# A change to a kernel

A Trainium2 kernel in raw Bass. Each change is traced through the code before it is run; then its result is given, and at the end why.

## The inputs

From the reference program:

~~~python
D_MODEL = 2048
BATCH = 1
SEQ = 256
DEPTH = 2
MIX_WIDTH = 2048
CONV_WIDTH = 1024
CONV_KERNEL = 31
MOBA_HEADS = 8
MOBA_HEAD_DIM = 128
MOBA_WIDTH = MOBA_HEADS * MOBA_HEAD_DIM
MOBA_BLOCK = 256
MOBA_TOPK = 3
MOBA_QCHUNK = 32
EVEN_IN = 3 * CONV_WIDTH + 4 * MOBA_WIDTH
DSA_HEADS = 16
DSA_HEAD_DIM = 128
DSA_WIDTH = DSA_HEADS * DSA_HEAD_DIM
Q_LORA = 512
KV_LORA = 256
IDX_HEADS = 16
IDX_DIM = 64
DSA_TOPK_MAX = 256
DSA_QCHUNK = 128
ODD_IN = Q_LORA + KV_LORA + IDX_DIM + IDX_HEADS + DSA_WIDTH
N_EVEN = (DEPTH + 1) // 2
N_ODD = DEPTH // 2
EPS = 1e-6
CHUNK = 64
N_MIXERS = 3
DA_HEAD_DIM = 128
DA_HEADS = D_MODEL // (2 * DA_HEAD_DIM)
DA_VALUE_DIM = 2 * DA_HEAD_DIM
Q_BLOCK = 128
S5_GROUP = 16
S5_GROUPS = D_MODEL // S5_GROUP
S5_STATE = 64
S5_DT_MIN = 0.001
S5_DT_MAX = 0.1
RET_QK_DIM = 256
RET_HEADS = D_MODEL // RET_QK_DIM
RET_V_DIM = 2 * RET_QK_DIM
ROPE_BASE = 10000.0
D_FF = 4 * D_MODEL
N_A = (DEPTH + N_MIXERS - 1) // N_MIXERS
N_C = DEPTH // N_MIXERS
def setup_inputs(seed=0):
    out = dict(first_inputs(seed))
    for name, value in second_inputs(seed + 1).items():
        if name != "x":
            out[name + "_2"] = value
    return out
def setup_inputs(seed=0):
    import zlib
    import numpy as np
    out = dict(_drawn_inputs(seed))
    spreads = {}
    factors = {'even_norm': 6.215,
     'even_b_glu': 7.424,
     'even_b_dw': 4.061,
     'even_conv_ln_g': 6.694,
     'even_conv_ln_b': 7.648,
     'even_b_pw': 4.753,
     'odd_norm': 3.673,
     'odd_q_norm': 5.036,
     'odd_kv_norm': 8.0,
     'odd_ik_ln_g': 5.045,
     'odd_ik_ln_b': 5.931,
     'norm_mlp_2': 2.677,
     'norm_final_2': 7.773,
     'a_subln_2': 3.842,
     'b_a_re_2': 64.0,
     'b_a_im_2': 35.128,
     'b_log_dt_2': 40.256,
     'b_b_re_2': 49.576,
     'b_b_im_2': 49.48,
     'b_c_re_2': 50.024,
     'b_c_im_2': 48.88}
    for name, (base, spread) in spreads.items():
        noise = np.random.default_rng([zlib.crc32(name.encode()), seed]).standard_normal(out[name].shape)
        drawn = base * np.exp(spread * noise) if base else spread * noise
        out[name] = jnp.asarray(drawn.astype(out[name].dtype))
    for name, factor in factors.items():
        out[name] = (out[name] * factor).astype(out[name].dtype)
    return out
~~~

## The kernel

This version passes the check below. Parts that the changes do not touch are left out, as marked.

~~~python
from contextlib import ExitStack
import itertools
import math
import numpy as np
import concourse.bass as bass
from concourse import mybir
ALU = mybir.AluOpType
ACT = mybir.ActivationFunctionType
AX = mybir.AxisListType
F32 = mybir.dt.float32
F32R = mybir.dt.float32r
I32 = mybir.dt.int32
# ... lines 13 to 34 left out
    def up(self, key, by=1):
        self.n += by
        self.at[key] = self.n
        return self.sem, by
# ... lines 39 to 46 left out
def build_program(nc, t):
    top = ExitStack()
    signals = []
    def sb(name, shape, dt=F32, ctx=top):
        return ctx.enter_context(nc.sbuf_tensor(name, shape, dt))
    def sig(name):
        signals.append(Signal(top.enter_context(nc.semaphore(f"s_{name}"))))
        return signals[-1]
# ... lines 55 to 60 left out
    WT = [sb("WT1", [128, 2, 4, 128], ctx=ctx)]
# ... lines 62 to 68 left out
    RD = [sb("RD2", [128, 2, 4, 160], ctx=ctx)]
# ... lines 70 to 74 left out
    A1h = sb("A1h", [128, 16, 256], F32R, ctx)
    A1l = sb("A1l", [128, 16, 256], F32R, ctx)
    ctx.close()
    HT = sb("HT", [128, 16, 256])
    US = sb("US", [128, 64, 64])
    CV = sb("CV", [128, 640])
    CID = sb("CID", [128, 256])
# ... lines 82 to 85 left out
    G = [top.enter_context(nc.psum_tensor(f"G{i}", [128, 512], F32)) for i in range(4)]
    TB = [top.enter_context(nc.psum_tensor(f"T{i}", [128, 512], F32)) for i in range(4)]
    PARITY = CV[:, NCOLS:NCOLS + 2]
    IDENT = CID[:, 0:128]
# ... lines 90 to 170 left out
    VAR5 = sb("VAR5", [128, 3072], ctx=ctxs)
    TCF, TSF = (t.rearrange("p a b -> p (a b)") for t in (TC[:, :, :], TS[:, :, :]))
    BR = [TCF[:, 1024 * i:1024 * i + 1024] for i in range(2)]
    T1, T2 = (TCF[:, 2048 + 512 * i:2560 + 512 * i].rearrange("p (a b) -> p a b", b=16) for i in range(2))
# ... lines 175 to 180 left out
    CDQ = [VAR5[:, 512 * i:512 * i + 512].rearrange("p (a b) -> p a b", b=128) for i in range(2)]
    CTM = [VAR5[:, 1024 + 512 * i:1536 + 512 * i].rearrange("p (a b) -> p a b", b=32) for i in range(2)]
    CTD = [VAR5[:, 2048 + 256 * i:2304 + 256 * i].rearrange("p (a b) -> p a b", b=16) for i in range(2)]
    MG, YG = ([VAR5[:, 512 * n + 256 * i:512 * n + 256 * i + 256] for i in range(2)] for n in (2, 3))
# ... lines 185 to 191 stand in the diff
    HPI = NS[:, 20:21]
    WT = [LAM[:, :, :, :].rearrange("p a b c -> p (a b c)").rearrange("p (a b c) -> p a b c", a=2, b=4)] + WT
# ... lines 194 to 200 stand in the diff
        RE = [sb(f"RE{i}{j}", [128, 512], ctx=ctx) for j in range(2)]
        SQ = [sb(f"SQ{i}{j}", [128, 512], ctx=ctx) for j in range(2)]
        B.append((sb(f"Bh{i}1", [128, 8, 256], F32R, ctx), sb(f"Bl{i}1", [128, 8, 256], F32R, ctx)))
# ... lines 204 to 208 left out
    WB = [sb(f"WB{i}", [128, 2, 4, 128], ctx=ctx) for i in range(2)]
    FD = [sb(f"FD{i}", [128, 4, 128], ctx=ctx) for i in range(2)]
    RD = [sb(f"RD{i}", [128, 2, 4, 160], ctx=ctx) for i in range(2)] + RD + [sb("RD3", [128, 2, 4, 160], ctx=ctx)]
    ZZ = [sb(f"ZZ{i}", [128, 2, 256], ctx=ctx) for i in range(2)]
    XX = [sb(f"XX{i}", [128, 2, 2, 256], ctx=ctx) for i in range(2)]
# ... lines 214 to 230 left out
    def weights(tag, w, K, n0, N=512, fm=False, first=0, steps=0, split=True):
# ... lines 232 to 234 left out
        bank = next(turn) if split else 2
        G_of[tag] = G[bank:bank + 2]
# ... lines 237 to 285 left out
    for i in range(4):
        weights(f"gl{i}", t["b_w_glu_2"][0], 2048, 512 * i, steps=1)
# ... lines 288 to 316 left out
    n_h = sig("n_h")
# ... lines 318 to 347 left out
    t_arg = sig("t_arg")
    t_tab = sig("t_tab")
    w_back = [sig(f"w_back{i}") for i in range(2)]
# ... lines 351 to 358 stand in the diff
    k_back = [sig(f"k_back{i}") for i in range(2)]
    mg = sig("mg")
    wt_t, wt_c = sig("wt_t"), sig("wt_c")
# ... lines 362 to 367 left out
    x_sum = sig("x_sum")
    fd_mm = sig("fd_mm")
    y_mm = sig("y_mm")
    gelu = sig("gelu")
    g_hi = sig("g_hi")
    g_low = sig("g_low")
# ... lines 374 to 381 stand in the diff
        return v.rearrange("p (k j) -> p j k", j=4)
    def block_bank(a):
        return G[a] if a < 2 else TB[2 + a % 2]
    def whole_bank(tag, i):
        return w_read[last_half(tag)] if i else bank0[tag]
    def x_ready(tag):
        return (x_up if tag[:2] == "gg" else ev_d)[tag, 1]
    def taken(tag, i):
        if tag == "s5_y":
            return gelu[14 + i]
        if tag == "s5_w":
            return wt_c[15]
        return ev_a[tag, i] if (tag, i) in ev_a.at else ev_d[tag, i]
    FIRST = [("turn", p) for p in range(2, 8)]
    STATS = [("turn", p) for p in range(4, 8)] + [("sq", 0), ("sq", 1), ("sq", 2), ("sq", 3), ("scale", 0), None, None,
                                                  ("rows", 0), ("gate", 0)]
# ... lines 398 to 417 left out
    def pe(e):
# ... lines 419 to 423 left out
        def beside(steps):
            side[0] = itertools.chain(side[0], steps)
# ... lines 426 to 428 left out
        def mm(out, lhsT, rhs, start, stop):
            return e.matmul(out, lhsT, rhs, start=start, stop=stop, skip_group_check=True)
        def gemm(tag, Ah, Al, ready=None, soon=None, at=2):
            kts, N, fm, order = SHAPE[tag]
            B, pair = G_of[tag], G.index(G_of[tag][0]) // 2
# ... lines 434 to 438 left out
            for h in range(kts // 2):
                n = next(half)
                e.wait_ge(*w_lo[n])
                for j in range(2):
                    kt = order[h // 2] + 2 * (h % 2) + j
                    if ready is not None:
                        ready(kt)
# ... lines 446 to 448 left out
                    if fm:
                        for s in range(4):
                            o = B[s // 2][:, 256 * (s % 2):256 * (s % 2) + 256]
                            ws = slice(128 * s, 128 * s + 128)
                            if fresh[0]:
                                fresh[0] = False
                                mm(o[:, 0:128], hi[:, ws], Ah[:, kt, 0:128], begin, False)
                                mm(o[:, 128:256], hi[:, ws], Ah[:, kt, 128:256], False, False)
                            else:
                                mm(o, hi[:, ws], Ah[:, kt, :], begin and s % 2 == 0, False)
                            mm(o, hi[:, ws], Al[:, kt, :], False, False)
                            m = mm(o, lo[:, ws], Ah[:, kt, :], False, end)
                            if end and s == 1:
                                m.then_inc(*bank0.up(tag))
                    else:
                        for i in range(2):
                            o = B[i][:, 0:N]
                            tk = slice(128 * i, 128 * i + 128)
                            mm(o, Ah[:, kt, tk], hi, begin, False)
                            mm(o, Ah[:, kt, tk], lo, False, False)
                            m = mm(o, Al[:, kt, tk], hi, False, end)
# ... lines 470 to 477 left out
        def gemm_by_tokens(tag, Ah, Al):
            N, B, pair = SHAPE[tag][1], G_of[tag], G.index(G_of[tag][0]) // 2
# ... lines 480 to 483 left out
            for i in range(2):
                o, tk = B[i][:, 0:N], slice(128 * i, 128 * i + 128)
                for kt in range(2 * RS):
                    n, j = ns[kt // 2], kt % 2
# ... lines 488 to 490 left out
                    mm(o, Ah[:, kt, tk], hi, kt == 0, False)
                    mm(o, Ah[:, kt, tk], lo, False, False)
                    m = mm(o, Al[:, kt, tk], hi, False, kt == 2 * RS - 1)
# ... lines 494 to 497 left out
        def norm_turn(ph, p):
            T = TB[2 + p % 2]
            if p >= 2:
                e.wait_ge(*(n_h if ph == "s" else n_l)[ph, p - 2])
# ... lines 502 to 517 left out
        def turn_p(T, p, key):
# ... lines 519 to 521 left out
            e.transpose(T[:, 256:384], p[:, 256:384], IDENT).then_inc(*p_t.up(key))
# ... lines 523 to 537 left out
        def a_ready(ph):
            def ready(kt):
                if kt % 2 == 0:
                    e.wait_ge(*n_l[ph, kt // 2])
# ... lines 542 to 551 left out
        def heads_e():
            for steps in HEADS_E:
                for what, h in steps:
# ... lines 555 to 565 left out
                    elif what == "mean":
                        e.wait_ge(*a_step["quads_y"])
                        mm(TB[1][:, 0:256], ONES, QS, True, True).then_inc(*t_mm.up(("ln", what)))
# ... lines 569 to 576 left out
                    elif what == "scores":
# ... lines 578 to 584 left out
                        mm(T[:, 128:384], QTe[:, h, 128:256], KTe[:, h, :], True, True).then_inc(*s_mm.up(("e", h)))
# ... lines 586 to 589 left out
                    elif what == "pv":
# ... lines 591 to 597 left out
                        mm(T[:, 128:256], Ve[:, 1, 128 * h:128 * h + 128], pT[:, 256:384], False, True).then_inc(
# ... lines 599 to 606 left out
        def pw_ready(kt):
            if kt % 2 == 0:
                e.wait_ge(*o_l["pw", kt // 2])
        def eo_ready(kt):
            if kt % 2 == 0:
                e.wait_ge(*(o_l["e", kt - 8 + 1] if kt >= 8 else o_l["ya", kt // 2]))
# ... lines 613 to 644 left out
        def q_ready(kt):
            if kt % 2 == 0:
                e.wait_ge(*o_l["cq", kt // 2])
# ... lines 648 to 652 left out
        def index_o():
            for h in range(16):
# ... lines 655 to 663 left out
                mm(T[:, 128:384], q[:, 128:256], k, True, True).then_inc(*s_mm.up(("ix", h)))
# ... lines 665 to 669 left out
        def round_o(heads):
            if "scores" in heads:
# ... lines 672 to 677 left out
                mm(T[:, 128:384], QTo[:, h, 128:256], k, True, True).then_inc(*s_mm.up(("o", h)))
# ... lines 679 to 691 left out
            if "keys" in heads:
# ... lines 693 to 698 left out
                mm(T[:, 0:256], w[:, 1, :], CKT[:, 1, :], False, True).then_inc(*k_mm.up(h))
# ... lines 700 to 704 left out
            if "pv" in heads:
# ... lines 706 to 712 left out
                mm(T[:, 128:256], V[:, 1, :], pT[:, 256:384], False, True).then_inc(*pv_mm.up(("o", h)))
# ... lines 714 to 742 left out
        for i in range(4):
            if i == 1:
                e.wait_ge(*k_c[15])
            gemm(f"oo{i}", A2ho, A2lo, None if i else (lambda kt: e.wait_ge(*o_l["o", kt])))
            beside(norm_block("a", i, f"oo{i}"))
        finish()
        def rescale():
            for what, k in (s or ("", 0) for s in RESCALE):
                if what == "exps":
                    e.wait_ge(*d_step["dots"])
                    mm(TB[2][:, 0:2], ONES, L[:, 0:2], True, True).then_inc(*t_mm.up("lam"))
# ... lines 754 to 758 left out
        def scores_a(i):
            Q, K = Qb[i % 2], Kb[i % 2]
            for h in (2 * i, 2 * i + 1):
                for u in range(2):
# ... lines 763 to 769 left out
                    mm(TB[u][:, 128:384], Q[:, c, 128:256], K[:, c, :], True, True).then_inc(*s_mm.up(("a", h, u)))
                    yield
        def outputs_a(i):
# ... lines 773 to 780 left out
            for h in hs:
# ... lines 782 to 788 left out
                mm(T[:, 0:256], pT[:, 0:128], v0, True, False)
                mm(T[:, 256:512], pT[:, 128:256], v0, False, False)
                mm(T[:, 256:512], pT[:, 256:384], v1, False, True).then_inc(*pv_mm.up(("a", h)))
                yield
            for h in hs:
                T = TB[h % 2]
                e.wait_ge(*o_d["a", h])
                for j in range(2):
                    for k in range(2):
                        m = e.transpose(T[:, 256 * j + 128 * k:256 * j + 128 * k + 128],
                                        OA[h % 2][:, k, 128 * j:128 * j + 128], IDENT)
# ... lines 800 to 803 left out
        for i in range(4):
            gemm(f"aq{i}", A1h, A1l, None if i else a_ready("a"))
            gemm(f"ak{i}", A1h, A1l)
            finish()
            beside(scores_a(i))
            gemm(f"av{i}", A1h, A1l)
            finish()
            beside(outputs_a(i))
        def ao_ready(kt):
            if kt % 2 == 0:
                e.wait_ge(*o_l["a", kt // 2])
# ... lines 815 to 818 left out
        def mlp(l, Ah, Al, ph, last=None):
            Bh, Bl = MLP[l][0:2]
            for s in range(9):
# ... lines 822 to 824 left out
                if s > 0:
                    o = (s - 1) % 2
                    for i in range(4):
# ... lines 828 to 830 left out
                        gemm(f"m{l}d{s - 1}{i}", Bh[o], Bl[o],
                             None if i else (lambda kt, s=s: kt % 2 or e.wait_ge(*m_l[l, s - 1, kt // 2])))
# ... lines 833 to 837 left out
        def turn_c():
            for n in range(C_STEPS[3] + 1):
                if n in C_STEPS:
# ... lines 841 to 844 left out
                    for i in range(2):
                        for c in range(4):
                            m = e.transpose(TB[2 + i][:, 128 * c:128 * c + 128], CDQ[i][:, c, :], IDENT)
# ... lines 848 to 850 left out
        def turn_w(a):
# ... lines 852 to 857 left out
            for i in range(2):
                for m in range(4):
                    tk = e.transpose(G[2 + i][:, 128 * m:128 * m + 128], WB[a % 2][:, i, m, :], IDENT)
            tk.then_inc(*wt_t.up(a))
        def within(a):
            T, W, R = block_bank(a), WB[a % 2], RD[a % 4]
# ... lines 864 to 867 left out
            else:
                e.wait_ge(*(n_h["s", 4 + a] if a < 4 else f_c[a - 2]))
            if a == 0:
                e.wait_ge(*eye["d"])
            for i in range(2):
                for m in range(4):
                    mm(T[32 * m:32 * m + 32, 0:128], W[:, i, m, 96:128], R[:, i, m, 0:128], i == 0, False)
            for m in range(4):
                tk = mm(T[32 * m:32 * m + 32, 0:32], IDENT[:, 32 * m:32 * m + 32], DD[:, a, :], False, True)
            tk.then_inc(*f_mm.up(a))
        def drive(a):
# ... lines 879 to 883 left out
            for i in range(2):
                for m in range(4):
                    tk = mm(T[:, 256 * i + 64 * m:256 * i + 64 * m + 64], WT[a % 2][:, i, m, :], US[:, 4 * a + m, :],
                            True, True)
            tk.then_inc(*b_mm.up(a))
        def feed(a):
# ... lines 890 to 905 stand in the diff
        beside(turn_c())
        mlp(0, A1h, A1l, "s", first_blocks)
        turn_w(0)
        rows("s", TB[1])
        turn_w(1)
        for a in range(16):
            drive(a)
# ... lines 913 to 928 stand in the diff
        mlp(1, A3h, A3l, None)
    def act(e):
        half, split, limit, side = itertools.count(), [0], [BEFORE_GL], [iter(())]
# ... lines 932 to 934 left out
        def beside(steps):
            side[0] = itertools.chain(side[0], steps)
# ... lines 937 to 939 left out
        def fn(out, in_, func, scale=1.0, bias=0.0):
            return e.activation(out, in_, func, scale=scale, bias=bias)
        def copy(out, in_, scale=1.0):
            return e.activation(out, in_, ACT.Copy, scale=scale, bias=0.0)
        def summed(out, in_, func, total, bias=0.0):
            return e.activation(out, in_, func, scale=1.0, bias=bias, accum_out=total)
        def split_next():
# ... lines 947 to 949 left out
            N = chunks[c][1][1]
# ... lines 951 to 954 left out
            copy(WH[:, n % RS, 0:2 * N], RAW[:, c % NR, h * 2 * N:(h + 1) * 2 * N]).then_inc(*w_hi.up(n))
        def gemm(tag, soon=None):
            for h in range(SHAPE[tag][0] // 2):
                n = next(half)
                while split[0] < min(n + RS, limit[0]):
                    split_next()
                if soon is not None and h == 2:
                    soon()
                step(STEPS[tag])
        def norm_high(ph, p, Ah, gains):
            T = pairs(TB[2 + p % 2][:, :])
            e.wait_ge(*n_t[ph, p])
            if ph == "s":
                for j in range(2):
                    a = copy(Ah[:, 2 * p + j, :].rearrange("p (j k) -> p j k", j=4),
                             T[:, j, :].rearrange("p (k j) -> p j k", j=4), gains(2 * p + j))
                a.then_inc(*n_h.up((ph, p)))
                return
            copy(Ah[:, 2 * p, :], T[:, 0, :], gains(2 * p))
            copy(Ah[:, 2 * p + 1, :], T[:, 1, :], gains(2 * p + 1)).then_inc(*n_h.up((ph, p)))
# ... lines 975 to 991 left out
        def root(tmp, m, key):
            e.wait_ge(*d_step[key, "mean"])
            fn(tmp, m, ACT.Sqrt).then_inc(*a_step.up((key, "root")))
# ... lines 995 to 1000 left out
        def high(hi, src, *ready):
            for w in ready:
                e.wait_ge(*w)
            return copy(hi, src)
        def take_fm(tag, dst, c0):
            for i in range(2):
                e.wait_ge(*whole_bank(tag, i))
                copy(dst[:, c0 + 2 * i:c0 + 2 * i + 2, :], pairs(G_of[tag][i][:, :])).then_inc(*ev_a.up((tag, i)))
        def take_tm(tag, dst, n0, ready):
            for i in range(2):
# ... lines 1011 to 1013 left out
                copy(dst[:, i, n0:n0 + 512], G_of[tag][i][:, :], RC[i]).then_inc(*ev_a.up((tag, i)))
        def silu_fm(tag, dst, c0):
            for i in range(2):
                o = dst[:, c0 + 2 * i:c0 + 2 * i + 2, :]
                e.wait_ge(*ev_d[tag, i])
                fn(o, o, ACT.Silu).then_inc(*act2.up((tag, i)))
        e.dma_start(IDENT, t["consts"][:, 0:128]).then_inc(*c_id.up("c", 16))
# ... lines 1021 to 1024 left out
        for p in range(4):
            norm_high("e", p, A1h, even_gain)
# ... lines 1027 to 1030 left out
        def gate(nb):
            for i in range(2):
                e.wait_ge(*ev_d[f"gt{nb}", i])
                for j in range(2):
                    s = 2 * i + j
                    a = fn(SG[:, s, :], SG[:, s, :], ACT.Sigmoid, bias=col("b_glu", 8 + 4 * nb + s))
# ... lines 1037 to 1061 left out
        def heads_e():
            for steps in HEADS_E:
                for what, h in steps:
                    if what in ("quads_y", "quads_sq"):
# ... lines 1066 to 1068 left out
                        copy(QS, TB[0][:, 0:256]).then_inc(*a_step.up(what))
                    elif what == "center":
                        e.wait_ge(*d_step["center", h])
                        fn(GA[:, h:h + 4, :], Y[:, h:h + 4, :], ACT.Square).then_inc(*a_step.up(("ln", h)))
                    elif what == "var":
                        root(LNV[1], LNV[0], "ln")
                    elif what == "silu":
                        e.wait_ge(*d_step["ln_out", h // 4 * 4])
                        fn(Y[:, h, :], Y[:, h, :], ACT.Silu, col("ln_g", h), col("ln_b", h)).then_inc(
# ... lines 1078 to 1080 left out
                    elif what == "split":
                        for k in (h, h + 2):
# ... lines 1083 to 1085 left out
                            copy(PWh[:, k:k + 2, :], Y[:, k:k + 2, :]).then_inc(*o_h.up(("pw", k // 2)))
                    elif what == "scores":
                        exps(SC[:, h % 2, :], 8 + 8 * (h % 2), ("e", h))
                    elif what == "turn":
# ... lines 1090 to 1092 left out
                        copy(SC[:, 2 + h % 2, :], TB[2][:, 0:384]).then_inc(*p_c.up(("e", h)))
                    elif what == "pv":
                        e.wait_ge(*o_d["e", h])
                        copy(A2he[:, 8 + h, :], BG[:, h, :]).then_inc(*o_h.up(("e", h)))
# ... lines 1097 to 1105 left out
        for nb in range(2):
            gemm(f"pw{nb}")
            for i in range(2):
                c = 4 * nb + 2 * i
                e.wait_ge(*ev_d[f"pw{nb}", i])
                copy(A2he[:, c:c + 2, :], GA[:, c:c + 2, :]).then_inc(*o_h.up(("ya", c // 2)))
# ... lines 1112 to 1119 left out
        for i in range(2):
# ... lines 1121 to 1126 left out
            copy(IW[:, i, :], T[:, 320:336], NS[:, 16 + i:17 + i]).then_inc(*ev_a.up(("ckv", i)))
# ... lines 1128 to 1134 left out
        def prep_o():
            for what in PREP_O:
# ... lines 1137 to 1156 left out
                elif what == "turn_ckv":
                    e.wait_ge(*t_mm["ckv"])
                    copy(CKT[:, :, :], pairs(TB[2][:, :])).then_inc(*a_step.up("ckt"))
                elif what == "turn_ik":
                    e.wait_ge(*t_mm["ik"])
                    fn(IKT, TB[3][:, 0:256], ACT.Identity, col("ik_g"), col("ik_b")).then_inc(*a_step.up("ik"))
# ... lines 1163 to 1173 left out
        def round_o(heads):
            if "weights" in heads:
# ... lines 1176 to 1181 left out
                copy(UKT[h % 2], G[1][:, 0:256].rearrange("p (a b) -> p a b", b=128)).then_inc(*uk_c.up(h))
            if "keys" in heads:
# ... lines 1184 to 1187 left out
                copy(KTo[h % 2], G[0][:, 0:256]).then_inc(*k_c.up(h))
            if "turn" in heads:
# ... lines 1190 to 1193 left out
                copy(PT[h % 2], TB[1][:, 0:384]).then_inc(*p_c.up(("o", h)))
# ... lines 1195 to 1197 left out
            if "pv" in heads:
                h = heads["pv"]
                e.wait_ge(*o_d["o", h])
                copy(A2ho[:, h, :], GT[:, h, :]).then_inc(*o_h.up(("o", h)))
            if "values" in heads:
# ... lines 1203 to 1206 left out
                copy(VO[h % 2], TB[2][:, 0:256].rearrange("p (a b) -> p a b", b=128)).then_inc(*v_c.up(h))
# ... lines 1208 to 1235 left out
        def rescale():
            for what, k in (s or ("", 0) for s in RESCALE):
                if what == "sq":
                    squares("a2", k, d_step["x", k])
                elif what == "exps":
                    e.wait_ge(*t_mm["lam"])
                    fn(L[:, 2:4], TB[2][:, 0:2], ACT.Exp).then_inc(*a_step.up("lam"))
# ... lines 1243 to 1250 left out
        def outputs_a(i):
# ... lines 1252 to 1254 left out
            for h in hs:
# ... lines 1256 to 1258 left out
                copy(PTa[h % 2][:, :], TB[2][:, 0:384]).then_inc(*p_c.up(("a", h)))
                yield
            for h in hs:
# ... lines 1262 to 1265 left out
                copy(O[:, :, :], pairs(TB[3][:, :])).then_inc(*a_step.up(("oa", h)))
# ... lines 1267 to 1270 left out
            for h in hs:
                e.wait_ge(*o_t["a", h])
                for j in range(2):
                    a = copy(A2ha[:, 2 * h + j, :], TB[h % 2][:, 256 * j:256 * j + 256], SUBG[:, j:j + 1])
# ... lines 1275 to 1290 left out
        for i in range(4):
            gemm(f"ao{i}")
            beside(norm_block("m0", i, f"ao{i}", A1h, mlp_gain(0)))
        finish()
        root(NS[:, 10:12], NS[:, 8:10], "m0")
        def mlp(l, ph, Ah, gains, last=None):
            Bh, Bl, RE, SQ = MLP[l]
            for s in range(9):
                if s < 8:
                    for nb in range(2):
                        tag = f"m{l}u{s}{nb}"
                        gemm(tag)
                        for i in range(2):
# ... lines 1304 to 1307 left out
                            fn(pairs(RE[i][:, :]), pairs(G_of[tag][i][:, :]), ACT.Relu).then_inc(*m_relu.up((tag, i)))
# ... lines 1309 to 1311 left out
                            copy(Bh[s % 2][:, k:k + 2, :], pairs(SQ[i][:, :])).then_inc(*m_h.up((l, s, k // 2)))
# ... lines 1313 to 1318 left out
        def params():
            for n in range(T_STEPS[3] + 1):
                if n == 30:
                    e.wait_ge(*d_step["fq"])
                    fn(aw[4], aw[3], ACT.Sin)
                    fn(aw[5], aw[3], ACT.Sin, 0.5).then_inc(*a_step.up("sin"))
                if n - 8 in C_STEPS:
# ... lines 1326 to 1329 left out
                    for i in range(2):
                        T = TB[2 + i][:, :].rearrange("p (a b) -> p a b", b=32)
                        copy(CTM[i], T)
                        copy(CTD[i][0:64], T[0:64, :, 0:16])
                        a = copy(CTD[i][64:128], T[64:128, :, 16:32])
# ... lines 1335 to 1338 left out
        def tables(q):
# ... lines 1340 to 1347 left out
            fn(v, k, ACT.Abs).then_inc(*t_tab.up((q, 2)))
# ... lines 1349 to 1352 left out
            fn(k, k, ACT.Sin, 2 * math.pi * (1 - 2e-7))
            yield
            fn(v, v, ACT.Sin, -2 * math.pi, HPI).then_inc(*t_tab.up((q, 3)))
        def turned(a):
# ... lines 1357 to 1359 left out
            for i in range(2):
                c = copy(WT[a % 2][:, i, :, :], G[2 + i][:, :].rearrange("p (a b) -> p a b", b=128))
            c.then_inc(*wt_c.up(a))
        def within(a):
# ... lines 1364 to 1366 left out
            copy(KD[a % 2], block_bank(a)[:, 0:128]).then_inc(*f_c.up(a))
        def decay(a):
            if a >= 2:
                e.wait_ge(*scan[a - 2])
            for m in range(4):
                d = copy(MG[a % 2][:, 64 * m:64 * m + 64], KEEP[:, :], M4[:, 4 * a + m:4 * a + m + 1])
            d.then_inc(*mg.up(a))
# ... lines 1374 to 1384 stand in the diff
            within(0)
        beside(params())
        mlp(0, "s", HT, lambda k: col("norm_mix", 16 + k), first_matrices)
# ... lines 1388 to 1392 left out
        for a in range(16):
            if a < 15:
                decay(a + 1)
            if a >= 2:
                gelu_of(a - 2)
            if 1 <= a < 15:
                turned(a + 1)
                within(a + 1)
            if a == 12:
# ... lines 1402 to 1421 stand in the diff
            yield
        beside(last_tiles())
        for b in range(4):
            gemm(f"gl{b}")
            if b == 0:
                e.dma_start(GR2[:, :], t["final2_row"]).then_inc(*c_row2.up("c", 16))
            for i in range(2):
                e.wait_ge(*whole_bank(f"gl{b}", i))
                if b:
                    e.wait_ge(*x_up[f"gg{b - 1}", i])
                copy(VL[i][:, :], G_of[f"gl{b}"][i][:, :]).then_inc(*ev_a.up((f"gl{b}", i)))
            gemm(f"gg{b}")
            for i in range(2):
                e.wait_ge(*whole_bank(f"gg{b}", i))
                fn(SGt[i][:, :], G_of[f"gg{b}"][i][:, :], ACT.Sigmoid).then_inc(*ev_a.up((f"gg{b}", i)))
# ... lines 1437 to 1440 left out
        for i in range(2):
# ... lines 1442 to 1445 left out
            fn(NS[:, 10 + i:11 + i], NS[:, 8 + i:9 + i], ACT.Sqrt).then_inc(*a_step.up((("f", i), "root")))
            e.wait_ge(*d_step["f", "r", i])
            for k in (0, 1):
                xs = X[:, i, 512 * k:512 * k + 512]
                e.wait_ge(*gain[k, i])
                copy(xs, xs, RC[i]).then_inc(*fin_a.up((k, i)))
    def dve(e):
# ... lines 1453 to 1456 left out
        def beside(steps):
            side[0] = itertools.chain(side[0], steps)
# ... lines 1459 to 1461 left out
        def tt(out, a, b, op):
            return e.tensor_tensor(out, a, b, op)
# ... lines 1464 to 1472 left out
        def split_next():
# ... lines 1474 to 1476 left out
            N = chunks[c][1][1]
            hi = WH[:, n % RS, 0:2 * N].bitcast(F32)
            e.wait_ge(*w_hi[n])
            tt(WL[:, n % RS, 0:2 * N], RAW[:, c % NR, h * 2 * N:(h + 1) * 2 * N], hi, ALU.subtract).then_inc(*w_lo.up(n))
        def gemm(tag, soon=None):
            for h in range(SHAPE[tag][0] // 2):
                n = next(half)
                while split[0] < min(n + RS, limit[0]):
                    split_next()
                if soon is not None and h == 2:
                    soon()
                step(STEPS[tag])
        def norm_low(ph, p, Ah, Al, gains):
            T = pairs(TB[2 + p % 2][:, :])
            e.wait_ge(*n_h[ph, p])
            for j in range(2):
                k = 2 * p + j
                d = stt(Al[:, k, :], T[:, j, :], gains(k), Ah[:, k, :].bitcast(F32), ALU.mult, ALU.subtract)
# ... lines 1495 to 1517 left out
        def rows_diagonal(ph):
            for i in range(2):
                d = ts(DG[:, 128 * i:128 * i + 128], IDENT, NS[:, 12 + i:13 + i], None, ALU.mult)
# ... lines 1521 to 1917 left out
        def mlp(l, ph, Ah, Al, gains, after=None):
# ... lines 1919 to 1966 left out
        def s5_params():
# ... lines 1968 to 2004 left out
            then(tt(cim, cim, t1, ALU.subtract))
# ... lines 2006 to 2010 left out
            for i, (p, q, op) in enumerate(((B0, B1, ALU.subtract), (B1, B0, ALU.add))):
                for h in range(2):
                    hs = slice(32 * h, 32 * h + 32)
# ... lines 2014 to 2026 left out
            for n, (x, y) in ((2, (1, 1)), (3, (2, 1)), (4, (2, 2))):
                then(tt(t1, pw[x][1], pw[y][1], ALU.mult))
                then(tt(pw[n][0], pw[x][0], pw[y][0], ALU.mult))
                then(tt(pw[n][0], pw[n][0], t1, ALU.subtract))
# ... lines 2031 to 2048 left out
            return v[:, 4 * a:4 * a + 4, :].rearrange("p a b -> p (a b)").unsqueeze(1).to_broadcast([128, 2, 256])
        def chain(a):
            n, B, W, Zz = a % 2, pairs(TB[a % 2][:, :]), XX[a % 2][:, 0, :, :], ZZ[a % 2]
            e.wait_ge(*b_mm[a])
# ... lines 2053 to 2060 stand in the diff
            tt(W[:, 0, :], W[:, 0, :], Zz[:, 1, :], ALU.add).then_inc(*b_sum.up(a))
            e.wait_ge(*b_sum[a])
            e.wait_ge(*mg[a])
            for i in range(2):
                d = e.tensor_tensor_scan(Zz[:, i, :], MG[n], W[:, i, :], 0.0, ALU.mult, ALU.add)
            d.then_inc(*scan.up(a))
            e.wait_ge(*scan[a])
            tt(XX[n][:, 0, :, :], Zz[:, :, :], rot(TC, a), ALU.mult)
# ... lines 2069 to 2076 stand in the diff
        e.wait_ge(*r_mm["s"])
        for j in range(4):
            d = e.tensor_copy(RBS[32 * j:32 * j + 32, :], TB[1][32 * j:32 * j + 32, j:256:4])
        d.then_inc(*d_step.up("rbs"))
        for a in range(16):
            chain(a)
# ... lines 2083 to 2099 stand in the diff
            yield
        beside(last_tiles())
        for b in range(4):
            gemm(f"gl{b}")
# ... lines 2104 to 2137 left out
    def pool(e):
# ... lines 2139 to 2152 left out
        def tt(out, a, b, op):
            return e.tensor_tensor(out, a, b, op)
# ... lines 2155 to 2163 left out
        def sums(out, ops):
            for g in range(2):
                ps, cs = slice(64 * g, 64 * g + 64), slice(16 * g, 16 * g + 16)
                for i in range(2):
                    d = tt(out[ps, i, :, :].rearrange("p a (b c) -> p a b c", c=32)[:, :, :, cs],
                           TP[2 * i][ps], TP[2 * i + 1][ps], ops[i])
# ... lines 2170 to 2183 left out
        for a in range(16):
            m = slice(4 * a, 4 * a + 4)
# ... lines 2186 to 2190 left out
            sums(STW, (ALU.subtract, ALU.add)).then_inc(*p_gen.up(("w", a)))
# ... lines 2192 to 2201 left out
        for a in range(16):
            q, m = a // 4, slice(4 * (a % 4), 4 * (a % 4) + 4)
# ... lines 2204 to 2216 left out
            sums(STR[:, :, :, 32:160], (ALU.add, ALU.subtract)).then_inc(*p_gen.up(("r", a)))
            e.wait_ge(*p_gen["r", a])
            e.dma_start(SPR[a], STR).then_inc(*sp_r.up(a, 16))
        for m in range(4):
            if m:
                e.wait_ge(*eye[m - 1])
                tt(EYE, EYE, IDENT[:, 32 * m:32 * m + 32], ALU.add).then_inc(*eye.up(m))
            else:
                e.tensor_copy(EYE, IDENT[:, 0:32]).then_inc(*eye.up(m))
# ... lines 2226 to 2231 left out
        for q in range(4):
            m = slice(16 * q, 16 * q + 16)
            tt(TC[:, m, :], iota.unsqueeze(1).to_broadcast([128, 16, 64]),
               FQ[:, m].unsqueeze(2).to_broadcast([128, 16, 64]), ALU.mult).then_inc(*t_arg.up((q, 0)))
        for q in range(4):
            m = slice(16 * q, 16 * q + 16)
            e.wait_ge(*t_tab[q, 1])
            tt(TS[:, m, :], TC[:, m, :], TS[:, m, :], ALU.subtract).then_inc(*t_arg.up((q, 1)))
        e.wait_ge(*w_read[last_half("m0d63")])
        e.wait_ge(*m_l[0, 7, 3])
        for i in range(2):
            e.memset(FD[i][:, :, :], 0.0).then_inc(*zeros.up("fd"))
        def inputs(a):
# ... lines 2245 to 2259 stand in the diff
                old = c - NR
                e.wait_ge(*w_lo[half_of[old, 1]])
            e.dma_start(raw_view(c), chunks[c][0]).then_inc(*w_in[c % NR].up(c, 16))
# ... lines 2263 to 2282 left out
        def readout_matrices(a):
            if a >= 4:
                e.wait_ge(*y_mm[a - 4])
# ... lines 2286 to 2288 left out
            e.dma_start(RD[a % 4][:, :, :, :], SPR[a]).then_inc(*r_back[a % 4].up(a, 16))
        def stacks(b):
            e.wait_ge(*n_h["s", 2 * b + 1])
            e.dma_start(HD[b], HT[:, 4 * b:4 * b + 4, :]).then_inc(*h_out[b].up("c", 16))
            e.wait_ge(*h_out[b]["c"])
            v = HD[b].rearrange("(m c) a (j k) -> j c a m k", c=32, k=64)
            for j in range(4):
                e.dma_start(US[32 * j:32 * j + 32, 16 * b:16 * b + 16, :].rearrange("p (a m) k -> p a m k", m=4),
                            v[j]).then_inc(*stack[b].up(j, 16))
# ... lines 2298 to 2300 left out
        def blocks_placed(a):
# ... lines 2302 to 2304 left out
            else:
                e.wait_ge(*zeros["fd"])
            v = KR[a].rearrange("(m c) x -> c m x", c=32)
# ... lines 2308 to 2323 stand in the diff
                drive_matrices(a)
                readout_matrices(a)
            stacks(0)
            stacks(1)
# ... lines 2328 to 2357 stand in the diff
            if c == first_chunk["oo1"]:
                latent_weights(1)
            if c == first_chunk["gl0"]:
                s5()
            if not 0 <= c - first_chunk["gl0"] <= 4:
                load(c)
        ov = t["out"][0].rearrange("(i p) n -> p i n", p=128)
        for i in range(2):
            for n, (b, waits) in enumerate((((0, 2), (fin_a[0, i], fin_a[1, i])), ((2, 4), (fin_d[2, i],)))):
                for w in waits:
                    e.wait_ge(*w)
                cs = slice(512 * b[0], 512 * b[1])
# ... lines 2370 to 2407 left out
def kernel(**inputs):
# ... lines 2409 to 2439 left out
    t = {n: nc.dram_tensor(f"in_{n}", v.shape, _mybir.dt.from_np(v.dtype), kind="ExternalInput").ap()
         for n, v in arrays.items()}
    t["out"] = nc.dram_tensor("out_0", (1, 256, 2048), _mybir.dt.from_np(_np.dtype("float32")), kind="ExternalOutput").ap()
# ... lines 2443 to 2445 left out
~~~

## The check

Each version is built for the chip and then run in the instruction-level simulator with its race detector on. The run must end, and the outputs must be finite and agree with the reference within bounds. A version can fail by a data race, a semaphore race, a deadlock, NaN or inf, wrong values, a read of memory that it has not written, or a refusal by the build. The simulator fills memory that was never written with NaN and refuses most reads of bytes that still belong to an earlier tile.

## Change 1, to the kernel above

~~~diff
--- before.py
+++ after.py
@@ -185,7 +185,7 @@
     DD = VAR5[:, 0:512].rearrange("p (a b) -> p a b", b=32)
     KD = [VAR5[:, 512 + 128 * i:640 + 128 * i] for i in range(2)]
     EYE = VAR5[:, 768:800]
-    YB = [VAR5[:, 2048 + 256 * i:2304 + 256 * i] for i in range(4)]
+    ZX = [VAR5[:, 2048 + 512 * i:2560 + 512 * i].rearrange("p (i a b) -> p i a b", i=2, b=64) for i in range(2)]
     MAG = M4[:, :]
     FQ = ST[:, :]
     iota = CV[:, COLS["w_dw"]:COLS["w_dw"] + 64]
@@ -194,7 +194,6 @@
     SPW = nc.dram_tensor("s5_w", (16, 128, 2, 4, 128), F32, kind="Internal").ap()
     HD = nc.dram_tensor("s5_h", (4, 128, 4, 256), F32, kind="Internal").ap()
     KR = nc.dram_tensor("s5_k", (16, 128, 128), F32, kind="Internal").ap()
-    YD = nc.dram_tensor("s5_y", (16, 4, 32, 4, 64), F32, kind="Internal").ap()
     SPR = nc.dram_tensor("s5_r", (16, 128, 2, 4, 160), F32, kind="Internal").ap()
     def mlp_memory(i, ctx):
         B = [(sb(f"Bh{i}0", [128, 8, 256], F32R, ctx), sb(f"Bl{i}0", [128, 8, 256], F32R, ctx))]
@@ -351,8 +350,7 @@
     r_back = [sig(f"r_back{i}") for i in range(4)]
     h_out = [sig(f"h_out{i}") for i in range(4)]
     stack = [sig(f"stack{i}") for i in range(4)]
-    y_out = [sig(f"y_out{i}") for i in range(2)]
-    y_back = [sig(f"y_back{i}") for i in range(4)]
+    y_t = sig("y_t")
     u_sc = sig("u_sc")
     eye = sig("eye")
     k_out = [sig(f"k_out{i}") for i in range(2)]
@@ -374,8 +372,6 @@
     gain = sig("gain")
     fin_a, fin_d = sig("fin_a"), sig("fin_d")
     out_done = [sig(f"out{i}") for i in range(4)]
-    def by_pair(v):
-        return v.rearrange("p (a b) -> p a b", b=64)
     def by_phase(v):
         return v.rearrange("p (j k) -> p j k", j=4)
     def in_time(v):
@@ -890,16 +886,30 @@
             e.wait_ge(*k_back[a % 2][a])
             if a >= 2:
                 e.wait_ge(*gelu[a - 2])
-            for m in range(4):
-                tk = mm(G[a % 2][:, 64 * m:64 * m + 64], FD[a % 2][:, m, :], US[:, 4 * a + m, :], m == 0, False)
+            for h in range(2):
+                for g in range(2):
+                    m = 2 * g + h
+                    tk = mm(G[a % 2][64 * g:64 * g + 64, 128 * h:128 * h + 128], US[:, 4 * a + m, :], FD[a % 2][:, m, :],
+                            h == 0, False)
             tk.then_inc(*fd_mm.up(a))
         def readout(a):
             e.wait_ge(*x_sum[a])
-            for m in range(4):
+            for h in range(2):
                 for i in range(2):
-                    tk = mm(G[a % 2][:, 64 * m + 1:64 * m + 64], RD[a % 4][:, i, m, 32:160], ZZ[a % 2][:, i, 64 * m:64 * m + 63],
-                            False, i == 1)
+                    for g in range(2):
+                        m = 2 * g + h
+                        tk = mm(G[a % 2][64 * g:64 * g + 64, 128 * h:128 * h + 128], ZX[a % 2][:, i, m, :],
+                                RD[a % 4][:, i, m, 32:160], False, i == 1)
             tk.then_inc(*y_mm.up(a))
+        def turn_y(a):
+            e.wait_ge(*gelu[a])
+            e.wait_ge(*(n_h["s", 6 + a] if a < 2 else g_low[a - 2]))
+            T, Yg = TB[2 + a % 2], YG[a % 2]
+            for j in range(4):
+                for g in range(2):
+                    ps = slice(64 * g, 64 * g + 64)
+                    tk = mm(T[ps, 256 + 64 * j:320 + 64 * j], Yg[ps, 64 * j:64 * j + 64], IDENT[ps, ps], True, True)
+            tk.then_inc(*y_t.up(a))
         def first_blocks():
             within(0)
             within(1)
@@ -913,16 +923,24 @@
             if 1 <= a < 15:
                 turn_w(a + 1)
                 within(a + 1)
+            if a >= 2:
+                turn_y(a - 2)
             if a:
                 feed(a - 1)
                 readout(a - 1)
-        def last_readout():
+        turn_y(14)
+        def last_tiles():
+            yield
             feed(15)
             readout(15)
+            yield
+            yield
+            turn_y(15)
+            yield
+        beside(last_tiles())
         on_pair[0], on_pair[1] = "s5_y", "s5_w"
         for i in range(4):
-            gemm(f"gl{i}", A1h, A1l, None if i else (lambda kt: e.wait_ge(*g_low[kt])),
-                 None if i else last_readout, 1)
+            gemm(f"gl{i}", A1h, A1l, None if i else (lambda kt: e.wait_ge(*g_low[kt])))
             gemm(f"gg{i}", A1h, A1l)
             beside(norm_block("m1", i, f"gg{i}"))
         finish()
@@ -1374,11 +1392,12 @@
         def gelu_of(a):
             e.wait_ge(*y_mm[a])
             if a >= 2:
-                e.wait_ge(*y_out[a % 2][a - 2])
-            fn(YG[a % 2], G[a % 2][:, 0:256], ACT.Gelu_apprx_tanh).then_inc(*gelu.up(a))
+                e.wait_ge(*y_t[a - 2])
+            fn(YG[a % 2].rearrange("p (j h c) -> p h j c", j=4, h=2),
+               G[a % 2][:, 0:256].rearrange("p (h j c) -> p h j c", h=2, j=4), ACT.Gelu_apprx_tanh).then_inc(*gelu.up(a))
         def high_tile(a):
-            e.wait_ge(*y_back[a % 4][a])
-            copy(in_time(A1h[:, a, :]), by_phase(YB[a % 4])).then_inc(*g_hi.up(a))
+            e.wait_ge(*y_t[a])
+            copy(in_time(A1h[:, a, :]), by_phase(TB[2 + a % 2][:, 256:512])).then_inc(*g_hi.up(a))
         def first_matrices():
             root(NS[:, 10:12], NS[:, 8:10], "s")
             turned(0)
@@ -1402,20 +1421,16 @@
                 limit[0] = first_half("gl0") + 2
                 for _ in range(2):
                     split_next()
-            if a >= 5:
-                high_tile(a - 5)
+            if a >= 2:
+                high_tile(a - 2)
         limit[0] = len(halves)
         gelu_of(14)
-        high_tile(11)
-        e.wait_ge(*y_mm[14])
+        high_tile(14)
         for _ in range(RS - 2):
             split_next()
-        high_tile(12)
-        gelu_of(15)
-        high_tile(13)
         def last_tiles():
             yield
-            high_tile(14)
+            gelu_of(15)
             yield
             yield
             high_tile(15)
@@ -2053,8 +2068,6 @@
             if a >= 2:
                 e.wait_ge(*x_sum[a - 2])
             tt(W, B, rot(TC, a), ALU.mult)
-            if a >= 2:
-                e.wait_ge(*y_mm[a - 2])
             tt(Zz[:, :, :], B, rot(TS, a), ALU.mult).then_inc(*b_rot.up(a))
             e.wait_ge(*b_rot[a])
             tt(W[:, 1, :], W[:, 1, :], Zz[:, 0, :], ALU.subtract)
@@ -2069,8 +2082,8 @@
             tt(XX[n][:, 1, :, :], Zz[:, :, :], rot(TS, a), ALU.mult).then_inc(*x_rot.up(a))
         def low_tile(a):
             e.wait_ge(*g_hi[a])
-            tt(in_time(A1l[:, a, :]), by_phase(YB[a % 4]), in_time(A1h[:, a, :]).bitcast(F32), ALU.subtract).then_inc(
-                *g_low.up(a))
+            tt(in_time(A1l[:, a, :]), by_phase(TB[2 + a % 2][:, 256:512]), in_time(A1h[:, a, :]).bitcast(F32),
+               ALU.subtract).then_inc(*g_low.up(a))
         for i in range(2):
             d = ts(DG[:, 128 * i:128 * i + 128], IDENT, NS[:, 12 + i:13 + i], None, ALU.mult)
         d.then_inc(*d_step.up(("s", "dg")))
@@ -2083,17 +2096,14 @@
             if a in (14, 15):
                 limit[0] = first_half("gl0") + 2
                 split_next()
-            if a >= 5:
-                low_tile(a - 5)
-        low_tile(11)
+            if a >= 2:
+                low_tile(a - 2)
         limit[0] = len(halves)
+        low_tile(14)
         for _ in range(RS - 2):
             split_next()
-        low_tile(12)
-        low_tile(13)
         def last_tiles():
             yield
-            low_tile(14)
             yield
             yield
             low_tile(15)
@@ -2245,15 +2255,20 @@
             m = slice(4 * a, 4 * a + 4)
             e.wait_ge(*stack[a // 4][3])
             tt(US[:, m, :], US[:, m, :], RBS[:, :].unsqueeze(1).to_broadcast([128, 4, 64]), ALU.mult).then_inc(*u_sc.up(a))
+        for i in range(2):
+            e.memset(ZX[i][:, :, :, 0:1], 0.0)
         e.wait_ge(*d_step["rbs"])
         inputs(0)
         for a in range(16):
             if a < 15:
                 inputs(a + 1)
             e.wait_ge(*x_rot[a])
-            x, z = ZZ[a % 2][:, :, :].rearrange("p i (a b) -> p i a b", b=64), XX[a % 2][:, :, :, :].rearrange("p i h (a b) -> p i h a b", b=64)
-            tt(x[:, 0, :, :], z[:, 0, 0], z[:, 1, 1], ALU.subtract)
-            tt(x[:, 1, :, :], z[:, 0, 1], z[:, 1, 0], ALU.add).then_inc(*x_sum.up(a))
+            if a >= 2:
+                e.wait_ge(*y_mm[a - 2])
+            x = ZX[a % 2][:, :, :, 1:64]
+            z = XX[a % 2][:, :, :, :].rearrange("p i h (a b) -> p i h a b", b=64)[:, :, :, :, 0:63]
+            tt(x[:, 0], z[:, 0, 0], z[:, 1, 1], ALU.subtract)
+            tt(x[:, 1], z[:, 0, 1], z[:, 1, 0], ALU.add).then_inc(*x_sum.up(a))
     def sp(e):
         def load(c):
             if c >= NR:
@@ -2308,16 +2323,6 @@
             for j in range(4):
                 e.dma_start(FD[a % 2][32 * j:32 * j + 32, :, 32 * j:128], v[:, :, 0:128 - 32 * j]).then_inc(
                     *k_back[a % 2].up(a, 16))
-        def gelu_out(a):
-            e.wait_ge(*gelu[a])
-            v = YD[a].rearrange("m c j k -> j c m k")
-            for j in range(4):
-                e.dma_start(v[j], by_pair(YG[a % 2][32 * j:32 * j + 32, :])).then_inc(*y_out[a % 2].up(a, 16))
-        def gelu_back(a):
-            e.wait_ge(*y_out[a % 2][a])
-            if a >= 4:
-                e.wait_ge(*g_low[a - 4])
-            e.dma_start(YB[a % 4], YD[a].rearrange("m c j k -> (m c) (j k)")).then_inc(*y_back[a % 4].up(a, 16))
         def s5():
             gl0, gg0 = first_chunk["gl0"], first_chunk["gg0"]
             for a in range(2):
@@ -2328,30 +2333,25 @@
             stacks(2)
             readout_matrices(2)
             readout_matrices(3)
-            for a in range(20):
-                if 2 <= a < 16:
+            for a in range(16):
+                if a >= 2:
                     blocks_placed(a)
                 if a < 14:
                     drive_matrices(a + 2)
                 if a == 0:
-                    stacks(3)
                     blocks_out(0)
                     blocks_out(1)
-                if a == 1:
                     blocks_placed(0)
                     blocks_placed(1)
+                if a == 1:
+                    stacks(3)
                 if 2 <= a < 14:
                     readout_matrices(a + 2)
-                if a >= 4:
-                    gelu_back(a - 4)
-                if 3 <= a < 19:
-                    gelu_out(a - 3)
                 if 1 <= a < 15:
                     blocks_out(a + 1)
                 if a in (3, 5, 7, 9):
                     load(gl0 + (a - 3) // 2)
-                if a == 17:
-                    load(gg0)
+            load(gg0)
         for c in range(NR, len(chunks)):
             if c == first_chunk["gate1"]:
                 latent_weights(0)
~~~

### Trace

1. The diff, hunk by hunk.
- `YB` (VAR5 2048..3071) becomes `ZX`, two views [128, 2, 4, 64] over the same columns.
- DRAM `YD` goes.
- `y_out` and `y_back` give way to `y_t`.
- `by_pair` goes.
- PE `feed` and `readout`: operands swapped, output `G[a % 2][64g:64g+64, 128h:128h+128]`. New `turn_y` writes `TB[2 + a % 2][:, 256:512]` from `YG`.
- PE loop: `turn_y(a - 2)`, `turn_y(14)`, side steps `last_tiles`.
- ACT `gelu_of` waits `y_t[a - 2]` and reorders columns. `high_tile` reads TB.
- ACT loop: lag 5 becomes 2, `gelu_of(15)` becomes a side step, the `y_mm[14]` wait goes.
- DVE `chain` loses `y_mm[a - 2]`.
- DVE `low_tile` reads TB.
- DVE loop: lag 2.
- Pool: memset of `ZX` column 0, sums go to `ZX`, wait `y_mm[a - 2]`.
- SP: `gelu_out` and `gelu_back` go.
- SP `s5`: 16 trips, `stacks(3)` and `blocks_placed(0)`, `blocks_placed(1)` move.

2. Are shapes and accumulation right in `feed` and `readout`? `lhsT` `US[:, 4a+m, :]` is [128, 64] and `rhs` `FD[:, m, :]` is [128, 128], so the output is [64, 128] at partition 0 or 64. The two `h == 0` matmuls start. The Trainium skill, "PSUM — Partial Sum Buffer", states that a start clears the bank's bits only on the quadrants written: g=0 clears quadrants 0-1, g=1 quadrants 2-3. The `h == 1` matmuls meet clear bits in columns 128..255 and overwrite. `readout` then adds on set bits. Row k of `ZX` holds state k-1 with a zero at k=0, the old shift `64m+1`. The sum is unchanged.

3. Does the layout return to what `high_tile` expects? G holds partition (g, k), column (h, j, c). Gelu writes `YG` columns as (j, h, c). `turn_y` takes `Yg[ps, 64j:64j+64]` as `lhsT`, K = k, M = (h, c), times `IDENT[ps, ps]`, a 64×64 identity. The result is partition 64g+32h+c = 32m+c for m = 2g+h, column 256+64j+k. That equals the old `"(m c) (j k)"` of `YB`.

4. Are the `turn_y` writes kept apart in the bank? Tile a=0, j=0: g=0 reads operands at partitions 0..63 and writes `TB[2][0:64, 256:320]`; g=1 reads at 64..127 and writes `TB[2][64:128, 256:320]`, with no wait between. These are two row tiles writing one bank. The same PSUM page quotes AWS that different row tiles cannot access one bank at once and that software must order them; its measured error is for one bank × quadrant. Here row tile 0 writes only quadrants 0-1 and row tile 64 only quadrants 2-3, for j = 0..3. The Trainium skill does not say that different quadrants collide for row tiles; the suspicion stays as a possible conflict, not a certain one.

5. Does `turn_y` meet `within` in `TB[2]`/`TB[3]`? `block_bank(a)` is `TB[2 + a % 2]` for a ≥ 2. PE trip 2 runs `within(3)` into TB[3], then `turn_y(0)` into TB[2], whose last reader is ACT `within(2)`, issued in ACT trip 1. `turn_y(0)` waits `gelu[0]`, from ACT trip 2. The scalar queue is strict FIFO, and `f_c[2]` precedes that increment in its stream. Trip 15: `turn_y(13)` on TB[3] waits `gelu[13]`, after ACT `within(15)` of trip 14. DVE's earlier reads are covered by `g_low[a - 2]`, which follows `g_hi[a - 2]`. That direction closes.

6. The other direction: PE `within(a)` writing a bank that ACT or DVE reads. PE trip 3 runs `within(4)` into `TB[2][:, 0:128]`. Its printed wait is `n_h["s", 4 + a] if a < 4 else f_c[a - 2]`, so `f_c[2]`, raised in ACT trip 1. The previous PE trip issued `turn_y(0)` into `TB[2][:, 256:512]`, read by ACT `high_tile(0)` at the end of ACT trip 2 and DVE `low_tile(0)` at the end of DVE trip 2. Which later signals has PE seen? `turn_w(4)` and `drive(3)` have their waits left out, as have lines 864 to 867. The ACT signals they can use are `wt_c[3]` from trip 2, before `high_tile(0)`, or `wt_c[4]`. `wt_c[4]` is raised in ACT trip 3, after `high_tile(0)`, but it is a reader's signal used by `drive(4)`, after `within(4)`. DVE signals after `low_tile(0)` start with `chain(3)`, which needs `b_mm[3]` from this trip; `x_sum[3]` is first awaited in trip 4. The diff adds no `g_hi` or `g_low` wait to `within`, and the passing code had no reader of that bank half to wait for. So PE writes TB[2], all four quadrants, with no order against `low_tile(0)` reading it.

7. A second pair in that bank: ACT `within(4)` copies `TB[2][:, 0:128]` in trip 3, while DVE `low_tile(0)` waits only `g_hi[0]`. ACT trip 3 waits `scan[2]`, `y_mm[1]`, `y_t` none for a=1, and `f_mm[4]`; all can precede `low_tile(0)`. The PSUM page counts read against read and disjoint columns as a collision. The pattern repeats each trip: `within(9)` against tile 5 on TB[3], up to `within(15)` against tile 11. The bytes differ (0..127 against 256..511) and the starts clear only bits, so values hold; the fault is a bank conflict.

8. Are `ZX` accesses ordered? `CTD` occupies VAR5 2048..2559, now under `ZX[0]`; its readers are left out. The memset follows `w_read[last_half("m0d63")]` and `m_l[0, 7, 3]`. It has no increment; `readout(0)` relies on `x_sum[0]` from a later pool instruction writing columns 1..63 on the same partitions. Reuse is closed by `y_mm[a - 2]`. `YG` is 1536..2047, clear of `ZX`; its reuse is closed by `y_t[a - 2]`.

9. Removed waits. `chain` no longer shares `ZZ` with PE, and pool no longer writes it, so `y_mm[a - 2]` is not needed; `x_sum[a - 2]` still guards `XX`. `y_out`/`y_back` waits went with their buffers. The dropped `y_mm[14]` is inside `gelu_of(14)`.

10. Can the loop deadlock? PE trip 2: `turn_y(0)` needs `gelu[0]`, which needs `y_mm[0]` from trip 1. ACT `high_tile(0)` needs `y_t[0]` from PE trip 2, which needs `wt_c[2]` from trip 1. DVE `low_tile(0)` follows. SP now places blocks 0 and 1 at a=0, earlier than before. In the tail `turn_y(14)` needs `gelu[14]` and `g_low[12]`, both reachable. `gl0` waits `g_low[15]` at kt=15, in its eighth half; with `steps=1` the side steps reach `turn_y(15)` by the fourth or fifth. The use of `taken("s5_y")`, which needs `gelu[15]`, is left out; which pair `gl0` takes cannot be read. No cycle appears in the printed lines.

11. Weighing. Layout, accumulation and progress close on printed lines. Steps 6 and 7 show TB[2] accessed by PE, ACT and DVE without order from trip 3 on, on disjoint columns; step 4 adds a possible row-tile conflict one trip earlier, and step 8 a memset with no increment of its own. The missing order in step 6 holds on every schedule unless an omitted line of `within` already waits on tile a-4. The forecast is a data race, a bank conflict on TB[2].

Verdict before the run: it fails with a data race (chance of passing: 40 in 100).

### Result

The version failed with a data race.

~~~text
PsumBankConflict: PSUM bank conflict (core 0): PE WRITE(T2) and the earlier Activation READ(T2) both use PSUM bank 6, partitions 0-31, and nothing orders them: the earlier instruction is Activation instruction #1235 and engine PE is only synchronized with Activation instructions through #1233.
Prior Instruction I-4722 : ACT Activation wait:S[s_y_t]>=1 out=[dt.float32r@A1h_set:[[4096, 128], [1, 4], [4, 64]]] in=[dt.float32@T2_set+256:[[512, 128], [1, 256]], 0, 1, 0] func=ActivationFunctionType.Copy  update:S[s_g_hi]++1
Current Instruction I-24923 :  PE Matmult wait:S[s_f_c]>=3 out=[dt.float32@T2_set:[[512, 32], [1, 128]]] in=[dt.float32@RD0_set:[[1280, 128], [1, 128]], dt.float32@WB0_set+96:[[1024, 128], [1, 32]]] start_tensor_calc=True stop_tensor_calc=False tile_size=(128, 32) tile_position=(0, 0) 
~~~

## Trying a fix

Step 6 found it: `f_c` at 3 is `within(4)`'s wait, its PE write to T2 unordered against ACT's `y_t` at 1 read, `high_tile(0)`. `within(a)` must also wait for `low_tile(a - 4)`; `g_low` covers both readers and, through `f_mm`, step 7's ACT pair.

~~~diff
--- before.py
+++ after.py
@@ -864,4 +864,6 @@
             else:
                 e.wait_ge(*(n_h["s", 4 + a] if a < 4 else f_c[a - 2]))
+                if a >= 4:
+                    e.wait_ge(*g_low[a - 4])
             if a == 0:
                 e.wait_ge(*eye["d"])
~~~

`g_low[a - 4]` follows `g_hi[a - 4]`, so PE writes only after both readers finish. In PE trip a, `within(a + 1)` awaits tile a-3, whose turn and `drive(a - 1)` were issued in trip a-1, so no printed cycle arises. The message came after `turn_y(0)`, which passed its own row tiles. The remaining risk is the tail, where `gl0` likely takes the pair G[2:4], and omitted readers of the old VAR5 views; it seems small. Chance of passing: 83 in 100.

The patched version passed the check.

The run confirms that the wait removes the reported conflict and that no cycle or second fault appears; the patched version was not run on a chip. It cures the fault and keeps the change whole, giving up the overlap of `within(a)` with the readers of tile a-4. For a ≥ 4, `g_low[a - 4]` alone could replace `f_c[a - 2]`, which it implies. The `f_mm` link and the pair of `gl0` rest on left-out lines.

## Why change 1 failed

The rule comes from the Trainium skill, "PSUM — Partial Sum Buffer": two engines must be ordered per bank × quadrant, even on disjoint columns. Before the change `f_c[a - 2]` was enough in the loop, because it covered the `KD` copy that read the bank.

A chip would be harmed whenever the accesses overlap in time: the page gives a collision error and mostly wrong read data (not run). The patched version keeps the two row tiles of `turn_y` in one bank; the simulator pass settles nothing about that on a chip.

The trace in hindsight. Step 6 decided it: right write, bank and wait. It closed on `low_tile(0)`; the message names `high_tile(0)`, which it also listed.

Step 6, "no reader of that bank half to wait for", is false as a statement about all of `within`: `norm_high` reads `TB[2 + p % 2][:, :]`, and `within(2)` and `within(3)` wait `n_h["s", 6]` and `n_h["s", 7]`. It holds from a = 4.

Step 7, "so values hold", is false for a chip: colliding readers mostly get wrong data.

Steps 6, 7, 8 and 10 rested on left-out lines. The message settles that no omitted PE wait covers `high_tile(0)`, and the passing run that the loop and its tail end without a deadlock. Step 11, "progress close on printed lines", is therefore false: step 10 itself found that the use of `taken("s5_y")` and the pair of `gl0` cannot be read. The row tiles of step 4 and the memset of step 8 remain in the patched version.

To carry over. When a change places a new result in unused columns of a PSUM bank that another loop stage already writes, list every access that other engines make to the same quadrants of that bank, reads included, and check that each is ordered with the new write and the new reads, directly or through a chain of signals. Disjoint columns in the same quadrants give no protection.
